# A change to a kernel

A Trainium2 kernel in raw Bass. Each change is traced through the code before it is run; then its result is given, and at the end why.

## The inputs

From the reference program:

~~~python
D_MODEL = 1024
BATCH = 1
SEQ = 256
DEPTH = 2
CHUNK = 64
Q_BLOCK = 128
HEAD_DIM = 64
A_HEADS = 8
A_KV_HEADS = 2
A_WINDOW = 128
A_WINDOW_CHUNKS = A_WINDOW // CHUNK
B_HEADS = 8
FORGET_BIAS_INIT = 2.0
C_HEADS = D_MODEL // (2 * HEAD_DIM)
A_Q = A_HEADS * HEAD_DIM
A_KV = A_KV_HEADS * HEAD_DIM
B_W = B_HEADS * HEAD_DIM
EVEN_IN = A_Q + 2 * A_KV + 3 * B_W + B_HEADS
EVEN_MIX = A_Q + B_W
C_QK = 2 * C_HEADS * HEAD_DIM
C_V = C_HEADS * 2 * HEAD_DIM
ODD_IN = 2 * C_QK + C_V
D_FF = 2816
N_EXPERTS = 8
TOP_K = 2
D_FF_EXPERT = 3584
MOE_BLOCK = 256
N_EVEN = (DEPTH + 1) // 2
N_ODD = DEPTH // 2
ALPHA = (2.0 * DEPTH) ** 0.25
BETA = (8.0 * DEPTH) ** -0.25
LN_EPS = 1e-5
RMS_EPS = 1e-5
NEG_INF = -1e30
kernel_name = "hybrid_swa_fox_diffattn_moe_deepnorm"
_drawn_inputs = setup_inputs
def setup_inputs(seed: int = 0) -> dict:
    key = jax.random.key(seed)
    ks = iter(jax.random.split(key, 32))
    def nrm(shape, scale):
        return scale * jax.random.normal(next(ks), shape, jnp.float32)
    D = D_MODEL
    return {
        "x": nrm((BATCH, SEQ, D), 1.0),
        "e_w_in": nrm((N_EVEN, D, EVEN_IN), D ** -0.5),
        "e_b_forget": FORGET_BIAS_INIT + nrm((N_EVEN, B_HEADS), 0.1),
        "e_sinks": nrm((N_EVEN, A_HEADS), 0.5),
        "e_w_out": nrm((N_EVEN, EVEN_MIX, D), BETA * EVEN_MIX ** -0.5),
        "e_ln1_g": 1.0 + nrm((N_EVEN, D), 0.02),
        "e_ln1_b": nrm((N_EVEN, D), 0.02),
        "e_w_gate": nrm((N_EVEN, D, D_FF), D ** -0.5),
        "e_w_up": nrm((N_EVEN, D, D_FF), D ** -0.5),
        "e_w_down": nrm((N_EVEN, D_FF, D), BETA * D_FF ** -0.5),
        "e_ln2_g": 1.0 + nrm((N_EVEN, D), 0.02),
        "e_ln2_b": nrm((N_EVEN, D), 0.02),
        "o_w_in": nrm((N_ODD, D, ODD_IN), D ** -0.5),
        "o_lambda_q1": nrm((N_ODD, HEAD_DIM), 0.1),
        "o_lambda_k1": nrm((N_ODD, HEAD_DIM), 0.1),
        "o_lambda_q2": nrm((N_ODD, HEAD_DIM), 0.1),
        "o_lambda_k2": nrm((N_ODD, HEAD_DIM), 0.1),
        "o_subln_g": 1.0 + nrm((N_ODD, 2 * HEAD_DIM), 0.02),
        "o_w_out": nrm((N_ODD, C_V, D), BETA * C_V ** -0.5),
        "o_ln1_g": 1.0 + nrm((N_ODD, D), 0.02),
        "o_ln1_b": nrm((N_ODD, D), 0.02),
        "o_w_router": nrm((N_ODD, D, N_EXPERTS), D ** -0.5),
        "o_w_gate": nrm((N_ODD, N_EXPERTS, D, D_FF_EXPERT), D ** -0.5),
        "o_w_up": nrm((N_ODD, N_EXPERTS, D, D_FF_EXPERT), D ** -0.5),
        "o_w_down": nrm((N_ODD, N_EXPERTS, D_FF_EXPERT, D), BETA * D_FF_EXPERT ** -0.5),
        "o_ln2_g": 1.0 + nrm((N_ODD, D), 0.02),
        "o_ln2_b": nrm((N_ODD, D), 0.02),
    }
def setup_inputs(seed=0):
    import zlib
    import numpy as np
    out = dict(_drawn_inputs(seed))
    spreads = {}
    factors = {'e_b_forget': 64.0,
     'e_sinks': 8.0,
     'o_lambda_q1': 3.264,
     'o_lambda_k1': 5.007,
     'o_lambda_q2': 3.233,
     'o_lambda_k2': 4.407,
     'o_subln_g': 7.521,
     'o_ln2_g': 7.793,
     'o_ln2_b': 7.844}
    for name, (base, spread) in spreads.items():
        noise = np.random.default_rng([zlib.crc32(name.encode()), seed]).standard_normal(out[name].shape)
        drawn = base * np.exp(spread * noise) if base else spread * noise
        out[name] = __import__('jax').numpy.asarray(drawn.astype(out[name].dtype))
    for name, factor in factors.items():
        out[name] = (out[name] * factor).astype(out[name].dtype)
    return out
~~~

## The kernel

This version passes the check below. Parts that the changes do not touch are left out, as marked.

~~~python
from contextlib import ExitStack
import numpy as np
import concourse.bass as bass
from concourse import mybir
ALU = mybir.AluOpType
ACT = mybir.ActivationFunctionType
AX_X = mybir.AxisListType.X
F32 = mybir.dt.float32
F32R = mybir.dt.float32r
I32 = mybir.dt.int32
P = 128
D = 1024
TOK = 256
TB = TOK // P
KT = D // P
# ... lines 16 to 26 left out
UNIT = 2048
FC = D_FF // 256
EC = D_FFE // 512
U_IN_E, U_OUT, U_FFN, U_IN_O = 10, 4, 3 * FC, 12
# ... lines 31 to 33 left out
K_OUT_O = K_IN_O + U_IN_O
N_DENSE = K_OUT_O + U_OUT
PER_EXP = 6 * EC
SPLIT_AHEAD = 3
N_MOE = N_EXP * PER_EXP
N_PASS1 = N_MOE + SPLIT_AHEAD
DENSE_SLOTS = 7
SLOTS = 14
assert N_DENSE % DENSE_SLOTS == 0 and PER_EXP % SLOTS == 0
assert N_DENSE % SPLIT_AHEAD == 0 and PER_EXP % SPLIT_AHEAD == 0
FFN_ORDER = []
for _c in range(FC):
    FFN_ORDER += [("gate", _c), ("up", _c)] + ([("down", _c - 1)] if _c else [])
FFN_ORDER.append(("down", FC - 1))
EXP_ORDER = []
for _c in range(EC):
    EXP_ORDER += [("gate", _c, 0), ("gate", _c, 1), ("up", _c, 0), ("up", _c, 1)]
    if _c:
        EXP_ORDER += [("down", _c - 1, 0), ("down", _c - 1, 1)]
EXP_ORDER += [("down", EC - 1, 0), ("down", EC - 1, 1)]
C_ID, C_TRI, C_QS, C_IOTA, C_REV, C_TOK, C_ROW, C_END = 0, 128, 384, 388, 516, 524, 526, 534
BIAS_W = 384
B_A, B_B, B_C, B_END = 0, 384, 768, 1152
GROUPS = [("A", 0, 0), ("A", 1, 0), ("B", 0, 0), ("B", 1, 0),
          ("C", 0, 0), ("C", 1, 0), ("C", 0, 1), ("C", 1, 1)]
# ... lines 59 to 65 stand in the diff
    if what == "up" and c in (0, FC - 1):
        return c
    if what == "down" and c + 1 < FC - 1:
        return c + 1
    return None
def slope(h):
    return 2.0 ** (-(h + 1))
def dense_slot(k):
    if k < N_DENSE:
        return k % DENSE_SLOTS, k // DENSE_SLOTS + 1
    return moe_slot(k - N_DENSE)
def moe_slot(m):
    s = (m + DENSE_SLOTS) % SLOTS
    return s, (N_DENSE // DENSE_SLOTS if s < DENSE_SLOTS else 0) + m // SLOTS + 1
# ... lines 80 to 83 left out
def trunk(nc, x_in, w_dense, w_moe, cst, bias_cst, vec_rows, sinks, b_forget, lam_rows, subln, w_router, out):
    with ExitStack() as ctx:
        def sb(name, shape, dt=F32):
            return ctx.enter_context(nc.sbuf_tensor(name, shape, dt))
        def sem(name):
            return ctx.enter_context(nc.semaphore(name))
        raw = sb("raw", [P, SLOTS * UNIT])
        whi = sb("whi", [P, SPLIT_AHEAD, UNIT], F32R)
        wlo = sb("wlo", [P, SPLIT_AHEAD, UNIT], F32R)
        x = sb("x", [P, TB, D])
        acc = sb("acc", [P, TB, D])
        xt = sb("xt", [P, KT, 2, TOK], F32R)
# ... lines 96 to 100 left out
        con = sb("con", [P, C_END])
        wr = sb("wr", [P, KT, N_EXP])
        ohot_t = sb("ohot_t", [P, TOK], F32R)
# ... lines 104 to 121 left out
        cum_rows = nc.dram_tensor("cum_rows", (8, TOK), F32, kind="Internal").ap()
# ... lines 123 to 127 left out
        x_rows = nc.dram_tensor("x_rows", (TOK, D), F32, kind="Internal").ap()
        extra = raw[:, DENSE_SLOTS * UNIT:]
        qa = extra[:, 0:1024].rearrange("p (b t) -> p b t", t=TOK)
        ka = extra[:, 1024:1536].rearrange("p (b t) -> p b t", t=TOK)
        qb = extra[:, 1536:2560].rearrange("p (b t) -> p b t", t=TOK)
        kb = extra[:, 2560:3584].rearrange("p (b t) -> p b t", t=TOK)
        ve = extra[:, 3584:4864].rearrange("p (t n) -> p t n", t=TB)
        fz = extra[:, 5376:5520].rearrange("p (i n) -> p i n", n=16)
        qo = extra[:, 0:2048].rearrange("p (b t) -> p b t", t=TOK)
        ko = extra[:, 2048:4096].rearrange("p (b t) -> p b t", t=TOK)
        vo = extra[:, 4096:6144].rearrange("p (t n) -> p t n", t=TB)
        S = [extra[:, 6144 + 2048 * i:8192 + 2048 * i].rearrange("p (h n) -> p h n", h=8) for i in range(2)]
# ... lines 140 to 148 left out
        cum_t = biasb[0:8, 0, 0:TOK]
        cum_all = extra[:, 12288:14336].rearrange("p (h t) -> p h t", h=8)
        gb_extra = extra[:, 12288:14336].rearrange("p (i n) -> p i n", i=2)
        gb_last = raw[:, LAST_SLOT * UNIT:(LAST_SLOT + 1) * UNIT].rearrange("p (i n) -> p i n", i=2)
# ... lines 153 to 156 left out
        xo = raw[:, (LAST_SLOT + 1) * UNIT:(LAST_SLOT + 2) * UNIT].rearrange("p (t n) -> p t n", t=TB)
        bias = work[:, 0:B_END]
        xt_plain = [spare[:, 2048 - D * tb:3072 - D * tb].rearrange("p (k n) -> p k n", k=KT) for tb in range(TB)]
# ... lines 160 to 163 left out
        def out_half(t, nn):
            return t[:, 4 - 4 * nn:8 - 4 * nn, P:TOK]
        def expert_hidden(c, f):
            if c < EC - 1:
                return hth[:, f * P:(f + 1) * P], htl[:, f * P:(f + 1) * P]
            return xth[:, f, P:TOK], xtl[:, f, P:TOK]
        def expert_hidden_all(c):
            if c < EC - 1:
                return [t[:, :].rearrange("p (k n) -> p k n", k=4) for t in (hth, htl)]
            return [t[:, 0:4, P:TOK] for t in (xth, xtl)]
        def part_bank(q):
            return ps[(2, 3, 5, 6)[q]]
        def out_bank(nn):
            return ps[5 + nn][:, :].rearrange("p (k n) -> p k n", k=4)
        rt = [spare[:, 16 * i:16 * i + 16].rearrange("p (t n) -> p t n", t=TB) for i in range(16)]
        r1 = [spare[:, 256 + 2 * i:258 + 2 * i] for i in range(9)]
        ident = con[:, C_ID:C_ID + 128]
        tri = con[:, C_TRI:C_TRI + 128]
        ones = con[:, C_TRI + 128:C_TRI + 256]
        iota = con[:, C_IOTA:C_IOTA + 128]
        revidx = con[:, C_REV:C_REV + 8]
# ... lines 185 to 192 stand in the diff
        tables_in = sem("bias_and_router_in")
        gb_in = sem("gain_bias_in")
        hi_rdy = sem("hi_ready")
        lo_rdy = sem("lo_ready")
        w_used = sem("w_used")
        src_rdy = sem("src_ready")
        x_half = sem("x_first_half_ready")
        y_left = sem("branch_sum_left_halves_ready")
        xt_ps = sem("xt_in_psum")
        xth_rdy = sem("xth_ready")
        xtl_rdy = sem("xtl_ready")
        in_ev = sem("proj_evacuated")
        s_ps = sem("scores_in_psum")
# ... lines 206 to 292 left out
        BETWEEN = [{4: [("scores", 0, 4)], 5: [("turn", 0, 0), ("scores", 1, 0)],
                    6: [("values", 0, 0), ("turn", 1, 0)], 7: [("values", 1, 0)],
                    8: [("scores", 2, 8)]},
                   {4: [("scores", 4, 4)], 5: [("scores", 5, 0)], 8: [("scores", 6, 8)],
                    9: [("scores", 7, 0), ("turn", 6, 0)],
                    11: [("values", 6, 11), ("turn", 7, 0)]}]
# ... lines 299 to 303 left out
            return ps[2 * (h % 2) + h // 4], (h // 2 % 2) * 256
        def unit(t, j):
            return t[:, j % SPLIT_AHEAD, :]
        def as_cols(t, j):
            return unit(t, j).rearrange("p (k n) -> p k n", k=KT)
        def as_rows(t, j):
            return unit(t, j).rearrange("p (k n) -> p k n", k=2)
        def as_half(t, j):
            return unit(t, j).rearrange("p (k n) -> p k n", k=4)
        def yb(tb, n):
            return ps[4 + 2 * tb + n]
        block = ctx.enter_context(nc.Block())
        @block.sync
# ... lines 317 to 327 stand in the diff
            for m in range(SLOTS):
                if m < DENSE_SLOTS - 1:
                    sp.wait_ge(o_ps, 6)
                elif m == DENSE_SLOTS - 1:
                    for tb in range(TB):
                        sp.wait_ge(src_rdy, 7 + tb)
                        sp.dma_start(x_rows[tb * P:(tb + 1) * P, :], x[:, tb, :]).then_inc(xr_out, 16)
                else:
                    sp.wait_ge(lo_rdy, N_DENSE + m - 2 * DENSE_SLOTS + 1)
                load(w_moe[m], moe_slot(m)[0])
            with sp.Fori(0, N_EXP - 1) as e:
                for j in range(PER_EXP):
                    if j == 4:
                        sp.wait_ge(ye_rdy, e * 2 + 1)
                        sp.dma_start(y_rows[bass.ds(e * P, P), :], y).then_inc(y_out, 16)
                    sp.wait_ge(lo_rdy, e * PER_EXP + (N_DENSE + j + 1))
                    load(w_moe[e * PER_EXP + (SLOTS + j)], moe_slot(SLOTS + j)[0])
            for m in range(SLOTS + (N_EXP - 1) * PER_EXP, N_MOE):
                if m == SLOTS + (N_EXP - 1) * PER_EXP + 4:
                    sp.wait_ge(ye_rdy, (N_EXP - 1) * 2 + 1)
                    sp.dma_start(y_rows[(N_EXP - 1) * P:N_EXP * P, :], y).then_inc(y_out, 16)
                sp.wait_ge(lo_rdy, N_DENSE + m - SLOTS + 1)
                load(w_moe[m], moe_slot(m)[0])
            def store(n):
                for tb in range(TB):
                    for c, done, before in ((slice(0, 512), x_half, 6), (slice(512, D), src_rdy, 8)):
                        sp.wait_ge(done, before + 2 * n + tb + 1)
                        sp.dma_start(out[0, tb * P:(tb + 1) * P, c], xo[:, tb, c]).then_inc(stored, 16)
            sp.wait_ge(flag_rdy, 1)
            more = sp.value_load(flag[0:1, 0:1], min_val=0, max_val=1)
            store(0)
            with sp.If(more > 0):
                sp.wait_ge(stored, 64)
                for m in range(SLOTS):
                    load(w_moe[m], moe_slot(m)[0])
                with sp.Fori(N_EXP, 2 * N_EXP - 1) as e:
                    for j in range(PER_EXP):
                        sp.wait_ge(lo_rdy, e * PER_EXP + (N_DENSE + j + 1))
                        load(w_moe[(e - N_EXP) * PER_EXP + (SLOTS + j)], moe_slot(SLOTS + j)[0])
                for m in range(SLOTS + (N_EXP - 1) * PER_EXP, N_PASS1):
                    sp.wait_ge(lo_rdy, N_DENSE + N_MOE + m - SLOTS + 1)
                    load(w_moe[m], moe_slot(m)[0])
                store(1)
                sp.wait_ge(stored, 128)
            with sp.Else():
# ... lines 373 to 378 stand in the diff
            pool.dma_start(lam_in, lam_rows[0:3].partition_broadcast(P)).then_inc(small_in, 16)
            pool.dma_start(lam_in2, lam_rows[3].partition_broadcast(P)).then_inc(small_in, 16)
            pool.dma_start(sub_g, subln.partition_broadcast(P)).then_inc(small_in, 16)
            pool.wait_ge(loaded[1], 16)
            pool.dma_start(bias, bias_cst).then_inc(tables_in, 16)
            pool.dma_start(wr[:, :, :], w_router).then_inc(tables_in, 16)
            pool.memset(hth[:, :].bitcast(F32), 0.0).then_inc(zeros_rdy, 1)
            pool.wait_ge(zeros_rdy, 1)
            pool.wait_ge(cum_rdy, 1)
            pool.dma_start(cum_rows, cum_t).then_inc(cum_out, 16)
            pool.wait_ge(cum_out, 16)
            pool.dma_start(cum_all, cum_rows.partition_broadcast(P)).then_inc(cum_in, 16)
            for e in range(N_EXP):
                for c in (slice(0, 512), slice(512, D)):
# ... lines 393 to 396 left out
            def gather_rows(n):
                pool.wait_ge(ix_rdy, n - (N_EXP - 1))
                pool.wait_ge(ga_ps, n)
                pool.indirect_dma_start(out=xg, out_offset=None, in_=x_rows[:, :],
                                        in_offset=bass.IndirectOffsetOnAxis(ap=slot_tok[:, 0:1], axis=0),
                                        bounds_check=TOK - 1, oob_is_err=False).then_inc(ga_in, 16)
# ... lines 403 to 423 left out
            pool.wait_ge(lo_rdy, N_DENSE + N_MOE - SLOTS + 1)
# ... lines 425 to 427 left out
            with pool.If(more > 0):
# ... lines 429 to 431 left out
                pool.wait_ge(lo_rdy, N_DENSE + N_MOE + N_PASS1)
# ... lines 433 to 436 left out
        def _(pe):
# ... lines 438 to 445 left out
            def turn(t, tiles=range(4), wait=True):
                src = acc if t in (1, 4) else x
                for j in tiles:
                    if j == 2 and t in (2, 3, 5):
                        keep_warm(WARM_NORM, 3)
                    tb, half, bank = tile_of(t, j)
                    if t == 0:
                        pe.wait_ge(x_here[tb], 16)
                        pe.wait_ge(c_in, 16)
                    elif t == 1:
                        pe.wait_ge(o_ev, 2 * half + tb + 1)
                    elif t == 4 or half == 1:
                        pe.wait_ge(src_rdy, 2 * (t - 2) + tb + 1)
                    else:
                        pe.wait_ge(x_half, 2 * (t - 2) + tb + 1)
                    for i in range(4):
                        kt = 4 * half + i
                        r = pe.transpose(ps[bank][:, i * P:(i + 1) * P], src[:, tb, kt * P:(kt + 1) * P], ident)
                    r.then_inc(xt_ps, 1)
                if wait:
                    turned(t, tiles[-1])
            def turned(t, i):
                pe.wait_ge(xth_rdy, 4 * t + i + 1)
                pe.wait_ge(xtl_rdy, 4 * t + i + 1)
            def to_rows(k, bank, t=None):
                h, l = as_cols(whi, k), as_cols(wlo, k)
                for b in range(2):
                    for kt in range(KT):
                        if t and (b, kt) == (0, 4):
                            turned(t, 3)
                        c = slice(b * P, b * P + P)
                        r = three(ps[bank][:, b * TOK:(b + 1) * TOK], h[:, kt, c], l[:, kt, c],
                                  xth[:, kt, :], xtl[:, kt, :], kt == 0, kt == KT - 1)
                return r
            def to_rows_wide(k, bank, t=None):
                h, l = as_cols(whi, k), as_cols(wlo, k)
                for b in range(2):
                    for kt in range(KT):
                        if t and (b, kt) == (0, 4):
                            turned(t, 3)
                        c = slice(b * P, b * P + P)
# ... lines 487 to 500 stand in the diff
                return r
            def project(k0, kinds):
                g = 0 if k0 == 0 else 4
                seen = 0 if k0 == 0 else U_IN_E
                for i, width in enumerate(kinds):
# ... lines 506 to 514 stand in the diff
                    if k == 3:
                        cumulate()
                    for what, j, n in BETWEEN[g // 4].get(i, ()):
                        if n:
                            pe.wait_ge(in_ev, seen + n)
                        if what == "scores":
                            scores(j)
                        if what == "turn":
                            turn_probs(j)
                        if what == "values":
                            values(j)
            def scores(g):
                kind, qblk, mp = GROUPS[g]
                nk = P * (qblk + 1)
                q_cols = slice(qblk * P, qblk * P + P)
# ... lines 530 to 533 left out
                for h in SCORE_ORDER:
                    rows = slice(64 * (h % 2), 64 * (h % 2) + 64)
# ... lines 536 to 546 left out
            def cumulate():
# ... lines 548 to 551 left out
                o = ps[7][0:8, 0:TOK]
                mm(o[:, 0:P], logf[:, 0, :], tri, start=True, stop=True)
                mm(o[:, P:TOK], logf[:, 0, :], ones, start=True, stop=False)
                mm(o[:, P:TOK], logf[:, 1, :], tri, start=False, stop=True).then_inc(cum_ps, 1)
# ... lines 556 to 596 left out
            def mix(k, tb, first, last, lh, ll, parts=range(4)):
                h, l = as_rows(whi, k), as_rows(wlo, k)
                for i in parts:
                    r2, n = (i % 2, i // 2) if last else (i // 2, i % 2)
                    c = slice(n * 512, n * 512 + 512)
# ... lines 602 to 609 left out
            def out_rows(k0, u, tb, parts=range(4)):
                pe.wait_ge(lo_rdy, k0 + u + 1)
# ... lines 612 to 614 left out
            def even_end():
                k0 = K_OUT_E
                turn(1, (0, 1), False)
                scores(3)
                turned(1, 1)
# ... lines 620 to 628 left out
                turn(1, (2, 3), False)
                out_rows(k0, 1, 1)
                turned(1, 3)
# ... lines 632 to 634 left out
            def odd_end():
                k0 = K_OUT_O
                values(7)
                turn(4, (0, 1), False)
                turned(4, 0)
                out_rows(k0, 0, 0)
                out_rows(k0, 1, 0)
                turn(4, (2, 3), False)
                turned(4, 1)
                out_rows(k0, 2, 0)
                turned(4, 3)
                for u in range(2):
                    out_rows(k0, u, 1)
                out_rows(k0, 2, 1, range(2))
                out_rows(k0, 3, 0)
                out_rows(k0, 2, 1, range(2, 4))
                out_rows(k0, 3, 1)
            def down(c, tb, k):
                h, l = hidden(c)
                mix(k, tb, c == 0, c == FC - 1,
                    lambda r2, tb: h[:, r2, tb * P:(tb + 1) * P],
# ... lines 656 to 664 stand in the diff
            keep_warm(WARM_TURN, 6)
            turned(2, 2)
            for i, (what, c) in enumerate(FFN_ORDER):
                k = K_FFN + i
                pe.wait_ge(lo_rdy, k + 1)
                if what == "down":
                    if c < FC - 2:
                        pe.wait_ge(f_lo, c + 1)
                        down(c, 0, k)
                        down(c, 1, k)
                    elif c == FC - 1:
                        pe.wait_ge(f_lo, c)
                        down(c - 1, 0, k - 1)
# ... lines 678 to 686 left out
            turn(3, wait=False)
            keep_warm(WARM_TURN, 6)
            turned(3, 2)
# ... lines 690 to 694 left out
            def gather_part(q, tb):
                for kt in (2 * q + 1, 2 * q):
                    first = q == 2 and tb == 0 and kt == 2 * q + 1
                    c = slice(0 if first else (kt % 2) * P, (kt % 2) * P + P)
# ... lines 699 to 708 left out
            def logits(tb):
                for kt in range(KT):
                    if kt % 4 == 0:
                        pe.wait_ge(xth_rdy, 4 * 5 + 2 * tb + kt // 4 + 1)
                    r = mm(ps[4 + tb][:, 0:P].rearrange("p (r n) -> p r n", n=N_EXP), xt_plain[tb][:, kt, :],
                           wr[:, kt, :].unsqueeze(1).to_broadcast([P, P // N_EXP, N_EXP]),
                           start=kt == 0, stop=kt == KT - 1)
# ... lines 716 to 753 left out
            def find_rows(n):
                pe.wait_ge(oh_rdy, n - (N_EXP - 3))
                for tb in range(TB):
                    r = mm(ps[7][:, 256:257], ohot[:, tb, :], con[:, C_TOK + tb:C_TOK + tb + 1],
                           start=tb == 0, stop=tb == TB - 1)
                r.then_inc(ix_ps, 1)
            def turn_rows(n):
                pe.wait_ge(ga_in, n * 16)
                for kt in range(KT):
# ... lines 763 to 794 left out
            def expert(e, last=False, again=False):
# ... lines 796 to 802 left out
                def down(c, half, j, r2, n):
                    hh, hl = expert_hidden(c, 2 * half + r2)
                    cc = slice(n * 512, n * 512 + 512)
                    return three(ps[5 + n][:, :], hh, hl, as_rows(whi, j)[:, r2, cc], as_rows(wlo, j)[:, r2, cc],
                                 c == 0 and half == 0 and r2 == 0, c == EC - 1 and half == 1 and r2 == 1)
                for j, (what, c, half) in enumerate(EXP_ORDER):
# ... lines 809 to 813 left out
                    pe.wait_ge(lo_rdy, e * PER_EXP + (N_DENSE + j + 1))
# ... lines 815 to 834 left out
                    else:
                        bank = ps[(0 if what == "gate" else 2) + c % 2]
                        h, l = as_half(whi, j), as_half(wlo, j)
                        for i in range(4):
                            kt = 4 * half + i
                            r = three(bank[:, :], xth[:, kt, 0:P], xtl[:, kt, 0:P], h[:, i, :], l[:, i, :],
                                      kt == 0, kt == KT - 1)
# ... lines 842 to 883 left out
        def _(act):
            A = act.activation
            def hi(wait, used, j, slot):
                act.wait_ge(loaded[slot], wait)
                if used is not None:
                    act.wait_ge(w_used, used)
                A(unit(whi, j), raw[:, slot * UNIT:(slot + 1) * UNIT], ACT.Copy).then_inc(hi_rdy, 1)
            def split(k):
                s, n = dense_slot(k)
                hi(16 * n, k - SPLIT_AHEAD + 1 if k >= SPLIT_AHEAD else None, k, s)
            def splits(k):
                if k + 2 not in (K_FFN, K_IN_O, N_DENSE):
                    split(k + SPLIT_AHEAD)
            def turned(t, tiles=range(4)):
                for i in tiles:
                    tb, half, bank = tile_of(t, i)
                    act.wait_ge(xt_ps, 4 * t + i + 1)
                    A(xt_plain[tb][:, 4 * half:4 * half + 4, :] if t == 5 else
                      xth[:, 4 * half:4 * half + 4, tb * P:(tb + 1) * P],
                      ps[bank][:, :].rearrange("p (k n) -> p k n", k=4), ACT.Copy).then_inc(xth_rdy, 1)
# ... lines 904 to 915 left out
            def norm(k, n, t):
                A(stats[:, 0, 5:6], eps[:, 0:1], ACT.Sqrt)
                norm_root(n, 0)
                if t == 5:
                    turned(t, (0, 1))
                norm_root(n, 1)
                if t == 5:
                    split(k - 1 + SPLIT_AHEAD)
                    turned(t, (2, 3))
                else:
                    turned(t)
                    split(k - 1 + SPLIT_AHEAD)
# ... lines 928 to 935 left out
            def probs_out(g):
# ... lines 937 to 941 left out
                for half in range(2):
                    for kt in range(GROUPS[g][1] + 1):
# ... lines 944 to 946 left out
                        A(PT[g][:, kt, half * 512:(half + 1) * 512], ps[prob_banks(g)[n % 2]][:, :],
                          ACT.Copy).then_inc(pt_ev, 1)
                        n += 1
            def between(layer, i):
                steps = BETWEEN[layer].get(i, ())
                for what, g, _ in steps[::-1] if layer else steps:
                    if what == "scores":
                        exps(g)
                    if what == "turn":
                        probs_out(g)
            def even_end():
                turned(1, (0, 1))
# ... lines 959 to 961 left out
                split(U_IN_E - 1 + SPLIT_AHEAD)
                turned(1, (2, 3))
            def evac_even(i):
                b = ps[4 + i % 2][:, :].rearrange("p (b t) -> p b t", b=2)
                act.wait_ge(w_used, i + 1)
                if i == 0:
                    A(ve[:, :, 0:A_KV], b[:, :, 0:A_KV], ACT.Copy)
                    r = A(fz[:, 0, :].rearrange("p (t n) -> p t n", t=TB), b[:, :, A_KV:A_KV + 8], ACT.Copy)
                elif i < 3:
                    for s in range(2):
                        blk = 2 * (i - 1) + s
                        r = A(qa[:, blk, :], b[:, s, :], ACT.Copy, scale=con[:, C_QS + blk:C_QS + blk + 1])
                elif i == 3:
                    r = A(ka[:, :, :], b, ACT.Copy)
                elif i < 6:
                    r = A(qb[:, 2 * (i - 4):2 * (i - 4) + 2, :], b, ACT.Copy, scale=DH ** -0.5)
                elif i < 8:
                    r = A(kb[:, 2 * (i - 6):2 * (i - 6) + 2, :], b, ACT.Copy)
                else:
                    r = A(ve[:, :, A_KV + (i - 8) * 256:A_KV + (i - 7) * 256], b, ACT.Copy)
                r.then_inc(in_ev, 1)
            def evac_odd(i):
                b = ps[4 + i % 2][:, :].rearrange("p (b t) -> p b t", b=2)
                act.wait_ge(w_used, K_IN_O + i + 1)
                if i >= 8:
                    r = A(vo[:, :, (i - 8) * 256:(i - 7) * 256], b, ACT.Copy)
                else:
                    blk = 4 * (i // 4) + 2 * (i % 2)
                    if i % 4 < 2:
                        for s in range(2):
                            r = A(qo[:, blk + s, :], b[:, s, :], ACT.Copy,
                                  scale=con[:, C_QS + (blk + s) % 4:C_QS + (blk + s) % 4 + 1])
# ... lines 994 to 1010 stand in the diff
                if K_IN_O <= k < K_OUT_O:
                    evac_odd(k - K_IN_O)
                if k == K_FFN - 1:
                    norm(k, 0, 2)
                if K_FFN <= k < K_IN_O:
                    what, c = FFN_ORDER[k - K_FFN]
                    if what == "gate":
                        act.wait_ge(w_used, k + 1)
                        if c:
                            act.wait_ge(f_lo, c)
                        for b in range(2):
                            A(gate_sum[:, b, :], ps[b][:, TOK:], ACT.Copy).then_inc(f_part, 1)
                        act.wait_ge(f_gate, c + 1)
                        A(htmp[:, :], htmp[:, :], ACT.Silu).then_inc(f_silu, 1)
                    if what == "up":
# ... lines 1026 to 1028 left out
                        for b in range(2):
                            A(up_sum[:, b, :], ps[2 + b][:, TOK:], ACT.Copy).then_inc(f_part, 1)
                    n = hidden_after(what, c)
                    if n is not None:
# ... lines 1033 to 1036 left out
                        A(hidden(n)[0], gate_sum, ACT.Copy).then_inc(f_hi, 1)
                if k == K_IN_O - 1:
                    norm(k, 1, 3)
                if k == N_DENSE - 1:
                    norm(k, 2, 5)
                if k == 3:
                    act.wait_ge(cum_ps, 2)
                    A(cum_t, ps[7][0:8, 0:TOK], ACT.Copy).then_inc(cum_rdy, 1)
                if k not in (U_IN_E - 1, N_DENSE - 1):
# ... lines 1046 to 1061 left out
                if k == K_OUT_O - 1:
                    for tb in range(TB):
# ... lines 1064 to 1070 left out
                        turned(4, (2 * tb, 2 * tb + 1))
            split(N_DENSE - 1 + SPLIT_AHEAD)
            act.wait_ge(top_v, 1)
            A(r1[3], r1[2], ACT.Exp).then_inc(top_s, 1)
            def gathered(n):
                for q in range(2):
                    act.wait_ge(ga_ps, n + 1)
                    r = A(xth[:, 4 * q:4 * q + 4, 0:P], ps[1 + 2 * q][:, :].rearrange("p (k n) -> p k n", k=4), ACT.Copy)
                r.then_inc(ga_hi, 1)
            def gated(e, j, c):
                act.wait_ge(w_used, e * PER_EXP + (N_DENSE + j + 1))
                A(htmp[:, :], ps[c % 2][:, :], ACT.Silu).then_inc(m_silu, 1)
            def hidden_hi(e, c):
                act.wait_ge(m_tr, e * EC + (c + 1))
                A(expert_hidden_all(c)[0], ps[4][:, :].rearrange("p (k n) -> p k n", k=4), ACT.Copy).then_inc(m_hi, 1)
            def expert(e, last=False, again=False):
                for j, (what, c, half) in enumerate(EXP_ORDER):
# ... lines 1088 to 1092 left out
                    if j == PER_EXP - 1:
                        if last:
                            act.wait_ge(y_half, 1)
                            A(out_half(xth, 0), out_bank(0), ACT.Copy).then_inc(ye_rdy, 1)
                        act.wait_ge(w_used, e * PER_EXP + (N_DENSE + j + 1))
                        if not (last or again):
                            act.wait_ge(y_out, e * 16 + 16)
                        for nn in range(1 if last else 0, 2):
                            A(out_half(xth, nn) if last or again else y[:, nn * 512:(nn + 1) * 512].rearrange(
                                "p (k n) -> p k n", k=4), out_bank(nn), ACT.Copy).then_inc(ye_rdy, 1)
                    if j == 6 and last:
                        A(acc[:, :, :], x[:, :, :], ACT.Copy, scale=ALPHA).then_inc(acc_rdy, 1)
                    if j < PER_EXP - 3 or not last:
                        hi(e * (16 * (PER_EXP // SLOTS)) + 16 * n, e * PER_EXP + (N_DENSE + j + 1), j, s)
                    if j == 6 and (last or again):
                        act.wait_ge(oht_ps, e - (N_EXP - 2))
                        A(ohot_t[:, :], ps[7][:, 0:256], ACT.Copy).then_inc(oht_rdy, 1)
# ... lines 1110 to 1117 left out
            for q in range(4):
# ... lines 1119 to 1122 left out
                r = A(xth[:, 2 * q:2 * q + 2, 0:P], part_bank(q)[:, 0:2 * P].rearrange("p (k n) -> p k n", k=2), ACT.Copy)
# ... lines 1124 to 1133 left out
            with act.If(more > 0):
                for j in range(SPLIT_AHEAD):
                    s, n = moe_slot(N_MOE + j)
                    hi(16 * n, N_DENSE + N_MOE + j - SPLIT_AHEAD + 1, j, s)
# ... lines 1138 to 1147 left out
        def _(dve):
# ... lines 1149 to 1153 left out
            def lo(count, j, slot):
                dve.wait_ge(hi_rdy, count)
                dve.tensor_tensor(unit(wlo, j), raw[:, slot * UNIT:(slot + 1) * UNIT],
                                  unit(whi, j).bitcast(F32), ALU.subtract).then_inc(lo_rdy, 1)
            def split(k):
                lo(k + 1, k, dense_slot(k)[0])
            def splits(k):
                if k + 2 not in (K_FFN, K_IN_O, N_DENSE):
                    split(k + SPLIT_AHEAD)
            def turned(t, tiles=range(4)):
                for i in tiles:
                    tb, half, bank = tile_of(t, i)
                    part = (slice(None), slice(4 * half, 4 * half + 4), slice(tb * P, (tb + 1) * P))
                    dve.wait_ge(xth_rdy, 4 * t + i + 1)
                    dve.tensor_tensor(xtl[part], ps[bank][:, :].rearrange("p (k n) -> p k n", k=4),
                                      xth[part].bitcast(F32), ALU.subtract).then_inc(xtl_rdy, 1)
            def score_max(g):
# ... lines 1171 to 1177 left out
                for i, h in enumerate(SCORE_ORDER):
                    dve.wait_ge(s_ps, 4 * g + i // 2 + 1)
                    bank, c0 = score_at(h)
                    dve.tensor_tensor_reduce(
# ... lines 1182 to 1185 left out
                        op0=ALU.subtract if kind == "B" else ALU.add, op1=ALU.max,
# ... lines 1187 to 1251 left out
            def even_end():
                turned(1, (0, 1))
# ... lines 1254 to 1256 left out
                split(U_IN_E - 1 + SPLIT_AHEAD)
                turned(1, (2, 3))
            def odd_end():
                head_norm(0)
                head_norm_end(0)
                turned(4, (0, 1))
                split(K_OUT_O - 1 + SPLIT_AHEAD)
                head_norm(1)
                head_norm_end(1)
                turned(4, (2, 3))
# ... lines 1267 to 1269 left out
            def norm_sum(k, n, tb):
                for h in range(2):
# ... lines 1272 to 1277 left out
                    c = slice(h * 512, h * 512 + 512)
# ... lines 1279 to 1283 left out
            def norm_end(n, tb, roots, gb):
# ... lines 1285 to 1288 left out
                                              in1=gb[:, 0, :], op0=ALU.add, op1=ALU.mult))
                dve.wait_ge(std_rdy, roots + tb + 1)
                link(dve.reciprocal(std[:, tb, 0:1], std[:, tb, 0:1]))
                for c, done in ((slice(0, 512), x_half), (slice(512, D), src_rdy)):
                    dve.scalar_tensor_tensor(out=x[:, tb, c], in0=x[:, tb, c], scalar=std[:, tb, 0:1],
                                             in1=gb[:, 1, c], op0=ALU.mult, op1=ALU.add).then_inc(done, 1)
            def norm(k, n, roots, t):
                norm_sum(k, n, 0)
                norm_end(n, 0, roots, gb_extra)
                norm_sum(k, n, 1)
                norm_end(n, 1, roots, gb_extra)
                if k < N_DENSE - 1:
                    turned(t)
# ... lines 1302 to 1316 stand in the diff
                if K_IN_O <= k < K_OUT_O:
                    between(1, k - K_IN_O)
                if k == K_FFN - 1:
                    norm(k, 0, 0, 2)
                if K_FFN <= k < K_IN_O:
                    what, c = FFN_ORDER[k - K_FFN]
                    if what != "down":
                        n0, o, done = (0, gate_sum, f_gate) if what == "gate" else (2, up_sum, f_up)
                        for b in range(2):
                            dve.wait_ge(f_part, 4 * c + n0 + b + 1)
                            r = dve.tensor_tensor(o[:, b, :], ps[n0 + b][:, 0:TOK], o[:, b, :], ALU.add)
                        r.then_inc(done, 1)
                    if what == "up":
# ... lines 1330 to 1333 left out
                    if n is not None:
                        h, l = hidden(n)
                        dve.wait_ge(f_hi, n + 1)
                        dve.tensor_tensor(l, gate_sum, h.bitcast(F32), ALU.subtract).then_inc(f_lo, 1)
                if k == K_IN_O - 1:
                    norm(k, 1, 2, 3)
                if k == N_DENSE - 1:
                    norm(k, 2, 6, 5)
                if k == 5:
                    dve.wait_ge(cum_in, 16)
                    for h in range(8):
                        for b in range(TB):
                            c = slice(P * b, P * b + P * (b + 1))
                            r = dve.scalar_tensor_tensor(
                                out=biasb[:, h, c], in0=cum_all[:, h, 0:P * (b + 1)],
                                scalar=cumtok[:, b, h:h + 1], in1=bias[:, B_B + P * b:B_B + P * b + P * (b + 1)],
                                op0=ALU.subtract, op1=ALU.subtract)
                    r.then_inc(bb_rdy, 1)
                    dve.wait_ge(bb_rdy, 1)
                if k not in (U_IN_E - 1, K_OUT_O - 1, N_DENSE - 1):
                    splits(k)
                if k == 1:
# ... lines 1356 to 1362 left out
                    link(dve.tensor_tensor(lam[:, 2:3], lam[:, 1:2], lam[:, 0:1], ALU.subtract))
# ... lines 1364 to 1375 left out
                    link(dve.tensor_tensor(fz[:, 5, :], fz[:, 2, :], fz[:, 5, :], ALU.subtract))
# ... lines 1377 to 1382 left out
                    dve.tensor_tensor(logf[:, :, :], fz[:, 8, :].rearrange("p (t n) -> p t n", t=TB),
                                      fz[:, 7, :].rearrange("p (t n) -> p t n", t=TB), ALU.subtract).then_inc(fg_v, 1)
# ... lines 1385 to 1398 left out
            def second_unit_lo(part):
                j, s = N_DENSE + 1, dense_slot(N_DENSE + 1)[0]
                dve.wait_ge(hi_rdy, j + 1)
                c = slice(part * (UNIT // 2), (part + 1) * (UNIT // 2))
                return dve.tensor_tensor(unit(wlo, j)[:, c], raw[:, s * UNIT:(s + 1) * UNIT][:, c],
                                         unit(whi, j)[:, c].bitcast(F32), ALU.subtract)
# ... lines 1405 to 1427 left out
            dve.tensor_tensor(r1[2], r1[1], r1[0], ALU.subtract).then_inc(top_v, 1)
# ... lines 1429 to 1434 left out
            def slot_rows():
                link(dve.tensor_scalar(g1o, pos, P + 0.5, 4096.0, ALU.is_gt, ALU.mult))
                link(dve.tensor_tensor(g1o, g1o, pos, ALU.add))
                link(dve.tensor_tensor(g1o, g1o, con[:, C_ROW:C_ROW + N_EXP].unsqueeze(1).to_broadcast([P, TB, 8]), ALU.add))
                link(dve.tensor_tensor(oh2, chosen, oh1, ALU.subtract))
# ... lines 1440 to 1444 left out
            def expert_out_lo(n, last):
                for nn in range(2):
                    dve.wait_ge(ye_rdy, 2 * n + (nn + 2))
                    r = dve.tensor_tensor(out_half(xtl, nn), out_bank(nn), out_half(xth, nn).bitcast(F32), ALU.subtract)
# ... lines 1449 to 1457 left out
            def gathered(n):
                dve.wait_ge(ga_hi, n + 1)
                for q in range(2):
                    part = (slice(None), slice(4 * q, 4 * q + 4), slice(0, P))
                    r = dve.tensor_tensor(xtl[part], ps[1 + 2 * q][:, :].rearrange("p (k n) -> p k n", k=4),
                                          xth[part].bitcast(F32), ALU.subtract)
# ... lines 1464 to 1482 left out
            def hidden_lo(e, c):
                dve.wait_ge(m_hi, e * EC + (c + 1))
                h, l = expert_hidden_all(c)
                dve.tensor_tensor(l, ps[4][:, :].rearrange("p (k n) -> p k n", k=4), h.bitcast(F32),
                                  ALU.subtract).then_inc(m_lo, 1)
# ... lines 1488 to 1493 left out
            def expert(e, last=False, again=False):
                for j, (what, c, half) in enumerate(EXP_ORDER):
# ... lines 1496 to 1509 left out
                    if j < PER_EXP - 3 or not last:
                        lo(e * PER_EXP + (N_DENSE + j + SPLIT_AHEAD + 1), j, moe_slot(j + SPLIT_AHEAD)[0])
# ... lines 1512 to 1525 left out
            for q in range(4):
# ... lines 1527 to 1530 left out
                part = (slice(None), slice(2 * q, 2 * q + 2), slice(0, P))
                r = dve.tensor_tensor(xtl[part], part_bank(q)[:, 0:2 * P].rearrange("p (k n) -> p k n", k=2),
                                      xth[part].bitcast(F32), ALU.subtract)
                if q % 2:
                    r.then_inc(ga_left if q == 1 else ga_lo, 1)
            second_unit_lo(1).then_inc(lo_rdy, 1)
            split(N_DENSE - 1 + SPLIT_AHEAD)
# ... lines 1538 to 1574 left out
            def last_norm(n):
# ... lines 1576 to 1584 left out
                for tb in range(TB):
                    dve.wait_ge(std_rdy, 2 * n + 2 + tb + 1)
                    link(dve.reciprocal(std[:, tb, 0:1], std[:, tb, 0:1]))
                    for c, done in ((slice(0, 512), x_half), (slice(512, D), src_rdy)):
                        dve.scalar_tensor_tensor(out=xo[:, tb, c], in0=xo[:, tb, c], scalar=std[:, tb, 0:1],
                                                 in1=gb_last[:, 1, c], op0=ALU.mult, op1=ALU.add).then_inc(done, 1)
# ... lines 1591 to 1597 left out
            with dve.If(more > 0):
# ... lines 1599 to 1603 left out
                for j in range(SPLIT_AHEAD):
                    lo(N_DENSE + N_MOE + j + 1, j, moe_slot(N_MOE + j)[0])
# ... lines 1606 to 1613 left out
def constants():
# ... lines 1615 to 1624 left out
    c[:, C_TOK:C_TOK + TB] = np.arange(TOK).reshape(TB, P).T
    t, s = np.arange(TOK)[:, None], np.arange(TOK)[None, :]
# ... lines 1627 to 1629 left out
    for at, valid in ok.items():
        full = np.where(valid, 0.0 if at == B_B else near, -1e30 if at == B_B else -1e34)
        b[:, at:at + P] = full[0:P, 0:P]
        b[:, at + P:at + BIAS_W] = full[P:TOK, :]
    return c, b
def col_units(w):
    n = w.shape[1] // 256
    return w.reshape(KT, P, n, 256).transpose(2, 1, 0, 3).reshape(n, P, UNIT)
def row_units(w):
    n = w.shape[0] // 256
    return w.reshape(n, 2, P, D).transpose(0, 2, 1, 3).reshape(n, P, UNIT)
def dense_stream(e_w_in, e_w_out, e_w_gate, e_w_up, e_w_down, o_w_in, o_w_out):
# ... lines 1642 to 1649 left out
    part = {"gate": gate, "up": up, "down": down}
    ffn = np.stack([part[what][c] for what, c in FFN_ORDER])
    return np.concatenate([col_units(np.concatenate(cols, axis=1)), row_units(e_w_out), ffn,
                           col_units(o_w_in)[[0, 1, 4, 5, 2, 3, 6, 7, 8, 9, 10, 11]], row_units(o_w_out)])
def expert_stream(w_gate, w_up, w_down):
    out = np.empty((N_MOE + SPLIT_AHEAD, P, UNIT), w_gate.dtype)
    for e in range(N_EXP):
        for j, (what, c, half) in enumerate(EXP_ORDER):
# ... lines 1658 to 1663 left out
            out[e * PER_EXP + j] = u.transpose(1, 0, 2).reshape(P, UNIT)
    out[N_MOE:] = out[:SPLIT_AHEAD]
    return out
def kernel(**inputs):
# ... lines 1668 to 1670 left out
    cst, bias_cst = constants()
    arrays = {
        "x_in": a["x"],
        "w_dense": dense_stream(a["e_w_in"][0], a["e_w_out"][0], a["e_w_gate"][0], a["e_w_up"][0],
                                a["e_w_down"][0], a["o_w_in"][0], a["o_w_out"][0]),
        "w_moe": expert_stream(a["o_w_gate"][0], a["o_w_up"][0], a["o_w_down"][0]),
        "cst": cst,
# ... lines 1678 to 1684 left out
        "w_router": a["o_w_router"][0].reshape(KT, P, N_EXP).transpose(1, 0, 2),
# ... lines 1686 to 1690 left out
    out = nc.dram_tensor("out", (1, TOK, D), F32, kind="ExternalOutput").ap()
# ... lines 1692 to 1694 left out
~~~

## The check

Each version is built for the chip and then run in the instruction-level simulator with its race detector on. The run must end, and the outputs must be finite and agree with the reference within bounds. A version can fail by a data race, a semaphore race, a deadlock, NaN or inf, wrong values, a read of memory that it has not written, or a refusal by the build. The simulator fills memory that was never written with NaN and refuses most reads of bytes that still belong to an earlier tile. The race detector takes semaphore waits and drains, with what follows from them, as order. Queue order serves between TensorE's matmuls and transposes, except in the row-tile case below; on another engine it does not order a compute instruction's write after an earlier compute instruction's read, whatever the distance. It also counts as data races, when nothing orders them, two engines on one PSUM bank and 32-partition quadrant, reads included; two matmuls from different row tiles of one tiling mode into one bank and quadrant; and two Pool instructions in which different Q7 cores both read or both write the same 16 partitions, the cores being counted from each operand's start partition. A wait on an engine's compute instruction covers its earlier compute instructions. Most reads of SBUF or PSUM bytes last written under another tensor's name are refused, padding included.

## Change 1, to the kernel above

~~~diff
--- before.py
+++ after.py
@@ -59,7 +59,7 @@
 TR_BEFORE = [0]
 for _kind, _qblk, _map in GROUPS:
     TR_BEFORE.append(TR_BEFORE[-1] + (2 * (_qblk + 1) if _kind != "C" or _map == 1 else 0))
-WARM_START, WARM_FIRST, WARM_NORM = 9, 4, 12
+WARM_START, WARM_FIRST, WARM_NORM = 9, 6, 12
 WARM_ROUTE = 2
 WARM_TURN = 4
 def hidden_after(what, c):
@@ -185,8 +185,14 @@
         ps = [ctx.enter_context(nc.psum_tensor(f"ps{i}", [P, 512], F32)) for i in range(8)]
         loaded = [sem(f"loaded{i}") for i in range(SLOTS)]
         first_in = sem("first_half_unit_in")
-        first_hi = sem("first_half_unit_hi_ready")
-        first_lo = sem("first_half_unit_lo_ready")
+        q0_hi = sem("first_quarter_unit_hi_ready")
+        q0_lo = sem("first_quarter_unit_lo_ready")
+        q1_hi = sem("second_quarter_unit_hi_ready")
+        q1_lo = sem("second_quarter_unit_lo_ready")
+        q2_lo = sem("third_quarter_unit_lo_ready")
+        second_in = sem("second_unit_first_half_in")
+        second_hi = sem("second_unit_first_half_hi_ready")
+        table_in = sem("other_consts_in")
         c_in = sem("consts_in")
         x_here = [sem(f"x_block{tb}_in") for tb in range(TB)]
         small_in = sem("small_rows_in")
@@ -317,11 +323,14 @@
         def _(sp):
             def load(src, s):
                 sp.dma_start(raw[:, s * UNIT:(s + 1) * UNIT], src).then_inc(loaded[s], 16)
-            for tb in range(TB):
-                sp.dma_start(x[:, tb, :], x_in[0, tb * P:(tb + 1) * P, :]).then_inc(x_here[tb], 16)
+            sp.dma_start(x[:, 0, :], x_in[0, 0:P, :]).then_inc(x_here[0], 16)
             sp.dma_start(raw[:, 0:UNIT // 2], w_dense[0][:, 0:UNIT // 2]).then_inc(first_in, 16)
             sp.dma_start(raw[:, UNIT // 2:UNIT], w_dense[0][:, UNIT // 2:UNIT]).then_inc(loaded[0], 16)
-            for k in range(1, N_DENSE):
+            sp.dma_start(x[:, 1, :], x_in[0, P:TOK, :]).then_inc(x_here[1], 16)
+            sp.dma_start(raw[:, UNIT:UNIT + UNIT // 2], w_dense[1][:, 0:UNIT // 2]).then_inc(second_in, 16)
+            sp.dma_start(raw[:, UNIT + UNIT // 2:2 * UNIT], w_dense[1][:, UNIT // 2:UNIT]).then_inc(loaded[1], 16)
+            sp.dma_start(con[:, P:], cst[:, P:]).then_inc(table_in, 16)
+            for k in range(2, N_DENSE):
                 if k >= DENSE_SLOTS:
                     sp.wait_ge(lo_rdy, k - DENSE_SLOTS + 1)
                 load(w_dense[k], dense_slot(k)[0])
@@ -373,6 +382,9 @@
                 sp.wait_ge(stored, 64)
         @block.gpsimd
         def _(pool):
+            pool.wait_ge(q0_hi, 1)
+            pool.tensor_tensor(wlo[:, 0, 0:UNIT // 4], raw[:, 0:UNIT // 4], whi[:, 0, 0:UNIT // 4].bitcast(F32),
+                               ALU.subtract).then_inc(q0_lo, 1)
             pool.wait_ge(loaded[0], 16)
             pool.dma_start(snk[:, 0, :], sinks.partition_broadcast(P)).then_inc(small_in, 16)
             pool.dma_start(snk[:, 2, :], b_forget.partition_broadcast(P)).then_inc(small_in, 16)
@@ -487,14 +499,26 @@
                         mm(ps[bank + b][:, :], h[:, kt, c], xt[:, kt, :, :], start=kt == 0, stop=False)
                         r = mm(ps[bank + b][:, 0:TOK], l[:, kt, c], xth[:, kt, :], start=False, stop=kt == KT - 1)
                 return r
+            def first_waits(kt):
+                if kt == 0:
+                    turned(0, 0)
+                    pe.wait_ge(q0_lo, 1)
+                if kt == 2:
+                    pe.wait_ge(q1_lo, 1)
+                if kt == 4:
+                    turn(0, (2, 3), False)
+                    turned(0, 1)
+                    pe.wait_ge(q2_lo, 1)
+                if kt == 6:
+                    pe.wait_ge(lo_rdy, 1)
             def to_cols(k, bank, n, blocks=range(TB)):
                 h, l = as_cols(whi, k), as_cols(wlo, k)
                 for tb in blocks:
                     for kt in range(KT):
-                        if (k, tb, kt) == (0, 0, KT // 2):
-                            pe.wait_ge(lo_rdy, 1)
-                        if (k, tb, kt) == (0, 1, 0):
-                            turned(0, 3)
+                        if k == 0 and tb == 0:
+                            first_waits(kt)
+                        if (k, tb) == (0, 1) and kt in (0, 4):
+                            turned(0, 2 + kt // 4)
                         t = slice(tb * P, tb * P + P)
                         r = three(ps[bank][:, tb * 256:tb * 256 + n], xth[:, kt, t], xtl[:, kt, t],
                                   h[:, kt, 0:n], l[:, kt, 0:n], kt == 0, kt == KT - 1)
@@ -506,9 +530,7 @@
                     k = k0 + i
                     if i >= 2:
                         pe.wait_ge(in_ev, seen + i - 1)
-                    if k == 0:
-                        pe.wait_ge(first_lo, 1)
-                    else:
+                    if k:
                         pe.wait_ge(lo_rdy, k + 1)
                     r = to_cols(k, 4 + i % 2, width) if width else to_rows(k, 4 + i % 2, 3 if k == K_IN_O else None)
                     r.then_inc(w_used, 1)
@@ -656,9 +678,8 @@
                     lambda r2, tb: l[:, r2, tb * P:(tb + 1) * P])
             pe.wait_ge(zeroed, 1)
             keep_warm(WARM_START, 5, htmp[:, 0:P])
-            turn(0, wait=False)
+            turn(0, (0, 1), False)
             keep_warm(WARM_FIRST, 5)
-            turned(0, 1)
             project(0, [256] + 7 * [None] + [256, 256])
             even_end()
             turn(2, wait=False)
@@ -994,17 +1015,23 @@
                     else:
                         r = A(ko[:, blk:blk + 2, :], b, ACT.Copy)
                 r.then_inc(in_ev, 1)
-            act.dma_start(con[:, :], cst).then_inc(c_in, 16)
+            act.dma_start(con[:, 0:P], cst[:, 0:P]).then_inc(c_in, 16)
             act.wait_ge(c_in, 16)
             A(lam[:, 0:1], con[:, 0:1], ACT.Copy)
-            turned(0, (0, 1))
             act.wait_ge(first_in, 16)
-            A(whi[:, 0, 0:UNIT // 2], raw[:, 0:UNIT // 2], ACT.Copy).then_inc(first_hi, 1)
-            turned(0, (2, 3))
+            A(whi[:, 0, 0:UNIT // 4], raw[:, 0:UNIT // 4], ACT.Copy).then_inc(q0_hi, 1)
+            turned(0, (0,))
+            A(whi[:, 0, UNIT // 4:UNIT // 2], raw[:, UNIT // 4:UNIT // 2], ACT.Copy).then_inc(q1_hi, 1)
+            turned(0, (1,))
             act.wait_ge(loaded[0], 16)
             A(whi[:, 0, UNIT // 2:UNIT], raw[:, UNIT // 2:UNIT], ACT.Copy).then_inc(hi_rdy, 1)
-            split(1)
+            turned(0, (2, 3))
+            act.wait_ge(second_in, 16)
+            A(whi[:, 1, 0:UNIT // 2], raw[:, UNIT:UNIT + UNIT // 2], ACT.Copy).then_inc(second_hi, 1)
+            act.wait_ge(loaded[1], 16)
+            A(whi[:, 1, UNIT // 2:UNIT], raw[:, UNIT + UNIT // 2:2 * UNIT], ACT.Copy).then_inc(hi_rdy, 1)
             split(2)
+            act.wait_ge(table_in, 16)
             for k in range(N_DENSE):
                 if k < U_IN_E:
                     evac_even(k)
@@ -1302,15 +1329,23 @@
                     split(k - 1 + SPLIT_AHEAD)
             dve.memset(htmp[:, 0:P], 0.0).then_inc(zeroed, 1)
             link(dve.memset(eps[:, :], EPS))
-            dve.wait_ge(c_in, 16)
-            turned(0, (0, 1))
-            for part, ready, done in ((slice(0, UNIT // 2), first_hi, first_lo), (slice(UNIT // 2, UNIT), hi_rdy, lo_rdy)):
-                dve.wait_ge(ready, 1)
-                dve.tensor_tensor(wlo[:, 0, part], raw[:, part], whi[:, 0, part].bitcast(F32), ALU.subtract).then_inc(done, 1)
-                if ready is first_hi:
-                    turned(0, (2, 3))
-            split(1)
+            def first_lo(j, a, b):
+                return dve.tensor_tensor(wlo[:, j, a:b], raw[:, j * UNIT + a:j * UNIT + b],
+                                         whi[:, j, a:b].bitcast(F32), ALU.subtract)
+            turned(0, (0,))
+            dve.wait_ge(q1_hi, 1)
+            first_lo(0, UNIT // 4, UNIT // 2).then_inc(q1_lo, 1)
+            turned(0, (1,))
+            dve.wait_ge(hi_rdy, 1)
+            first_lo(0, UNIT // 2, 3 * UNIT // 4).then_inc(q2_lo, 1)
+            first_lo(0, 3 * UNIT // 4, UNIT).then_inc(lo_rdy, 1)
+            turned(0, (2, 3))
+            dve.wait_ge(second_hi, 1)
+            first_lo(1, 0, UNIT // 2)
+            dve.wait_ge(hi_rdy, 2)
+            first_lo(1, UNIT // 2, UNIT).then_inc(lo_rdy, 1)
             split(2)
+            dve.wait_ge(table_in, 16)
             for k in range(N_DENSE):
                 if k < U_IN_E:
                     between(0, k)
~~~

### Trace

1. Hunks in order, without judgement.
 - Constants: `WARM_FIRST` goes 4 to 6.
 - Semaphores: `first_hi` and `first_lo` go; `q0_hi`, `q0_lo`, `q1_hi`, `q1_lo`, `q2_lo`, `second_in`, `second_hi` and `table_in` come.
 - Sync: x block 0, unit 0 in two halves, x block 1, unit 1 in two halves (`second_in`, `loaded[1]`), `con[:, P:]` (`table_in`), then loads from k = 2.
 - Pool: waits `q0_hi`, subtracts into `wlo[:, 0, 0:512]`, reading `raw[:, 0:512]` and `whi[:, 0, 0:512]`, and increments `q0_lo`.
 - PE: `first_waits(kt)` inside `to_cols` for k = 0, tb = 0; tiles 2 and 3 of turn 0 move into it; at tb = 1 there are waits at kt 0 and 4; `project` drops its wait for k = 0; the start turns only tiles 0 and 1.
 - ACT: loads `con[:, 0:P]` only; splits unit 0 as 512, 512 and 1024 columns and unit 1 as two halves, with turn-0 copies between; waits `table_in`.
 - DVE: subtracts columns 512:1024, 1024:1536 and 1536:2048 of unit 0, then two halves of unit 1; waits `table_in`.

2. DMA counts. `loaded[0]` still gets 16 for its second half, and so does `loaded[1]`. For k = 8, `dense_slot(8)` gives slot 1 and n = 2, so ACT waits 32 on `loaded[1]`: 16 plus 16. `first_in`, `second_in`, `table_in` and `c_in` each receive one 16. The counts agree.

3. Does anyone read `con[:, P:]` before it lands? The first ACT read is `con[:, 0:1]`, within the identity columns covered by `c_in`. `evac_even` reads `C_QS` after `act.wait_ge(table_in, 16)`. DVE waits on the same semaphore before its k loop. PE reads `tri` and `ones` in `cumulate` at k == 3; its products use `logf`, which DVE writes after `table_in`, and PE has also waited `lo_rdy` 4, whose increment follows that DVE wait. The transposes read `ident`, columns 0:128. The default operand of `keep_warm` is left out, so nothing is concluded about it.

4. Turn-0 tile order. The t = 5 count `4 * 5 + 2 * tb + kt // 4 + 1` gives tile = 2·tb + half, and the old `turned(0, 1)` before block 0 fits that. Hence tile 0 serves kt 0..3 of tb 0, tile 1 serves kt 4..7, and tiles 2 and 3 serve tb 1. The new waits are `turned(0, 0)` at kt 0, `turned(0, 1)` at kt 4, `turned(0, 2)` and `turned(0, 3)` at tb 1. Every `xth` and `xtl` slice is covered.

5. Weight coverage at kt. `as_cols` gives 256 columns per kt, so kt 0..1 is 0:512 (`q0_lo`), kt 2..3 is 512:1024 (`q1_lo`), kt 4..5 is 1024:1536 (`q2_lo`) and kt 6..7 is 1536:2048 (`lo_rdy` 1). The `whi` parts come earlier in the same chains, since each low part waits for its high part. No read is early.

6. Could transposes of tiles 2 and 3 inside the group in bank 4 disturb it? `tile_of` is left out. The earlier code let PE begin k = 0 in bank 4 after `turned(0, 1)`, with tiles 2 and 3 possibly unread by ACT and DVE, and began `keep_warm` in bank 5 after all four turns. Tiles 2 and 3 sharing bank 4 would already have been a conflict and an overwrite there, so they lie elsewhere. The open partial sum keeps its bits, because the Trainium skill's PSUM page limits the clearing of `has_written` to the written bank and its quadrants.

7. Is there a wait cycle? ACT: `q0_hi`, then tile 0 (`xt_ps` 1), `q1_hi`, tile 1 (`xt_ps` 2), `hi_rdy` 1, then tile 2 (`xt_ps` 3). PE gives `xt_ps` 3 and 4 at kt 4, after `q0_lo` and `q1_lo`. Pool needs only `q0_hi`; DVE needs `xth_rdy` 1 and `q1_hi` for `q1_lo`. After that DVE passes tile 1, `hi_rdy` 1, `q2_lo`, `lo_rdy` 1, and tiles 2 and 3. Every increment precedes what depends on it, so no cycle appears.

8. The Pool operands are all in SBUF, start at partition 0, and have 4-byte dtypes. Subtraction is elementwise, and the inputs are ordered: ACT waited `first_in`, wrote `whi`, then incremented `q0_hi`. The Trainium skill does not say whether Pool may produce an F32R output; the printed lines hold no refusal.

9. Next question: who releases the bytes that Pool uses? For `wlo` slot 0, DVE rewrites it at unit 3 after `hi_rdy` 4; ACT's write of unit 3 waits `w_used` 1; PE gives that after waiting `q0_lo`. That chain closes for `wlo` and also for Pool's read of `whi`.

10. Now `raw` slot 0. The Sync loop runs k = 2..6 without a wait. At k = 7, `sp.wait_ge(lo_rdy, k - DENSE_SLOTS + 1)` is a wait for 1, then `load(w_dense[7], dense_slot(7)[0])` writes slot 0, `raw[:, 0:2048]`. Pool reads `raw[:, 0:512]` in the added `tensor_tensor`. Does `lo_rdy` 1 imply that this read is finished?

11. `lo_rdy` 1 comes from DVE's `first_lo(0, 3 * UNIT // 4, UNIT)`. Before it DVE waited `xth_rdy` 1 and 2, `q1_hi` and `hi_rdy` 1, all from ACT. ACT before `hi_rdy` 1 waited `c_in`, `first_in`, `xt_ps` 1 and 2, and `loaded[0]`. PE's increments to `xt_ps` 1 and 2 come from `turn(0, (0, 1), False)`, before `first_waits(0)` and so before its `pe.wait_ge(q0_lo, 1)`. No step on this path waits for Pool; Pool's `q0_lo` is awaited by PE alone among the printed lines.

12. Can PE's wait reach Sync another way? It first passes on through `xt_ps` 3, consumed by ACT's `turned(0, (2, 3))`, after `hi_rdy` 1, and by DVE's, after the `lo_rdy` 1 increment. Sync's earlier commands contain no other wait. In the old code DVE did all subtractions of unit 0, so `lo_rdy` 1 covered its earlier read of columns 0:1024; moving a quarter to Pool took that cover away. The read and the DMA write of the same 512 columns are therefore unordered, whichever ends first in time.

13. Unit 1: DVE's first half has no increment, but its second half increments `lo_rdy` to 2 on the same engine, and a wait on that covers the earlier subtraction. Sync's wait for 2 at k = 8 thus covers both DVE reads, and ACT's two copies through `second_hi` and `hi_rdy` 2. Slot 1 closes.

14. Weighing: reads, counts and bank use close, and no cycle exists. The open fault is Pool's read of `raw[:, 0:512]` against Sync's load of unit 7, present on every run because the missing order is structural. The forecast is a data race.

Verdict before the run: it fails with a data race (chance of passing: 5 in 100).

### Result

The version failed with a data race.

~~~text
RaceCondition: Single-core race (core 0)
WRITE(raw) without proper synchronization with prior op READ(raw) which is Pool instruction #6, but this WRITE is only synchronized with Pool instructions through #4. The current op is SDMA packets on HWDGE queue of SP (qSPDynamicHW) engines 0,1,2,3,4,5,6,7,8,9,10,11,12,13,14,15 (#12 on engine 0).
Prior Instruction I-1251 :  PL TensorTensor wait:S[first_quarter_unit_hi_ready]>=1 out=[dt.float32r@wlo_set:[[6144, 128], [1, 512]]] in=[dt.float32@raw_set:[[28672, 128], [1, 512]], dt.float32@whi_set:[[6144, 128], [1, 512]]] op=AluOpType.subtract  update:S[first_quarter_unit_lo_ready]++1
Current Instruction I-65 :  SP DMACopy wait:S[lo_ready]>=1 out=[dt.float32@raw_set:[[28672, 128], [1, 2048]]] in=[dt.float32@w_dense_set+1835008:[[2048, 128], [1, 2048]]] queue=qSPDynamicHW mode=Copy oob_is_err=True cce_op=AluOpType.bypass single_packet=False ant_dge_precooked=True  update:S[loaded0]+=16
~~~

## Trying a fix

Steps 10 to 12 found it: the message's Pool TensorTensor reads `raw` and increments `first_quarter_unit_lo_ready`, while the SP copy into slot 0 waits only `lo_ready` 1. Sync must also wait `q0_lo` 1 before unit 7, the sole dense load that overwrites Pool's source first.

~~~diff
--- before.py
+++ after.py
@@ -334,4 +334,6 @@
                 if k >= DENSE_SLOTS:
                     sp.wait_ge(lo_rdy, k - DENSE_SLOTS + 1)
+                if k == DENSE_SLOTS:
+                    sp.wait_ge(q0_lo, 1)
                 load(w_dense[k], dense_slot(k)[0])
             for m in range(SLOTS):
~~~

`q0_lo` reaches 1 when Pool's subtraction completes, so the load of unit 7 follows its read, and later loads follow in Sync's program. Pool needs only `q0_hi`, so the wait adds no cycle, and its count never grows past 1. `whi` and `wlo` slot 0 already close through PE's wait and `w_used` 1. What remains is a second fault in left-out lines, such as a read of `con`, or in values. Chance of passing: 88 in 100.

The patched version passed the check.

The run confirms that Sync's wait for `q0_lo` 1 closes the race in the simulator; the patched version was not run on a chip. It cures the fault and keeps Pool's share of the split. It gives up the load of unit 7 overlapping Pool's read. "Sync must also wait" is too strong: DVE could wait for `q0_lo` 1 before its `lo_rdy` 1 increment, which would order DVE's increment after Pool's read as well.

## Why change 1 failed

The rule comes from the check: a write after another engine's read needs order from semaphore waits or drains. Before the change DVE subtracted both halves of unit 0, so Sync's wait for `lo_rdy` 1 covered every subtracting read of slot 0.

The Trainium skill's overview calls unsynced concurrent access to one memory a real hazard. On a chip a late Pool read could take unit 7's weights; whether timing ever allows it was not tested.

The trace in hindsight. The forecast was right, by the real cause. Steps 10 to 12 decided it. The recount holds: slot 0 for k = 7, slot 1 and n = 2 for k = 8, `lo_rdy` 4 at `cumulate`, `w_used` 1 for unit 3. One detail of step 12 is false: DVE's `turned` does not wait on `xt_ps` but on `xth_rdy` 3, which ACT gives after `xt_ps` 3. The finding stands, since that wait too comes after the `lo_rdy` 1 increment.

Step 6 rested on the left-out `tile_of` and inferred the banks from the earlier code. Step 8 left open whether Pool may write F32R; the message lists that instruction as run, and the patched version passes with it, which settles it for the build and simulator only. The pass also settles the cycle and bank doubts of steps 6 and 7 in the simulator. The run named no second fault.

To carry over. When part of a buffer's reading moves to another engine, take each later refill of that buffer and check that its wait also follows from the new reader's completion, not only from the engine that kept the old semaphore.
